# Two-layer modulated transformer with four attention kinds and an MLP

A Trainium2 kernel in Tile, and a series of changes to it. Each change is traced through the code, then its result is given.

`weave` interleaves two streams in each layer: `fill_stream` runs the projections (`in_a` to `in_d`) for coming units, while the attention generators (`at_a` to `at_d`) consume the units that are ready. Weights and activations are split into a rounded part and a remainder, and `gemm` sums three products of them in PSUM on TensorE. ScalarE and VectorE evacuate the banks and compute softmax, norms and gates, and `SY` starts the loads and the partition copies. The norms pack their mean squares into 32-partition quarters, form the reciprocal root in `finish`, and spread it back with matmuls against `spread`. All tiles come from tagged pools with a fixed `bufs`, and Tile derives the waits for their data from the tile accesses and the slot releases.

## The inputs

The reference program's inputs, by name, type and shape:

~~~text
x: float32 [1, 512, 1024]
c: float32 [1, 1024]
ctx: float32 [1, 256, 1024]
c_ctx: float32 [1024]
w_mod: float32 [2, 1024, 6144]
b_mod: float32 [2, 6144]
norm1_g: float32 [2, 1024]
norm2_g: float32 [2, 1024]
w_in: float32 [2, 1024, 3072]
w_out: float32 [2, 1024, 1024]
a_qnorm_g: float32 [2, 64]
a_knorm_g: float32 [2, 64]
a_sink: float32 [2, 4]
b_qnorm_g: float32 [2, 32]
b_knorm_g: float32 [2, 32]
b_lambda_q1: float32 [2, 32]
b_lambda_k1: float32 [2, 32]
b_lambda_q2: float32 [2, 32]
b_lambda_k2: float32 [2, 32]
b_subln_g: float32 [2, 64]
c_decay_fwd: float32 [2, 4]
c_decay_bwd: float32 [2, 4]
c_gn_g: float32 [2, 64]
d_qnorm_g: float32 [2, 64]
d_knorm_g: float32 [2, 64]
d_rpb: float32 [2, 4, 15, 31]
w_mlp1: float32 [2, 1024, 4096]
w_mlp2: float32 [2, 4096, 1024]
~~~

## The kernel

This version passes the check below. Parts that the changes do not touch are left out, as marked.

~~~python
import math
from contextlib import ExitStack
import numpy as np
import concourse.bass as bass
import concourse.tile as tile
from concourse import mybir
from concourse._compat import with_exitstack
F32 = mybir.dt.float32
F32R = mybir.dt.float32r
AF = mybir.ActivationFunctionType
OP = mybir.AluOpType
PSUM = bass.MemoryType.PSUM
D = 1024
NX = 512
NC_ = 256
NT = NX + NC_
DEPTH = 2
DFF = 4096
EPS = 1e-6
NEG = -1e30
KC = 8
SRC_COLS = {'a_q': 0, 'a_k': 256, 'a_v': 384, 'b_q': 512, 'b_k': 768, 'b_v': 1024,
# ... lines 23 to 25 left out
    def add(name, base, cols):
        t.append((name, [SRC_COLS[base] + c for c in cols]))
# ... lines 28 to 37 left out
TILES = in_tiles()
TIDX = {n: i for i, (n, _) in enumerate(TILES)}
COLS = ['n1'] * 8 + ['n2'] * 8 + ['bm'] * 48 + ['aq', 'ak', 'bq', 'bk', 'bs', 'cg', 'dq', 'dk']
CB = {'n1': 0, 'n2': 8, 'bm': 16}
for _i, _n in enumerate(COLS[64:]):
    CB[_n] = 64 + _i
NCOL = len(COLS)
PRE = ['ak', 'av']
LOADS = 'x0 x1 x2 x3 m0 x4 x5 x6 x7 w0 m1 m2 m3 w1 m4 m5 m6 m7'
AHEAD = 12
LAG = 1
TM = 1
RT = 'pt'
L0_0 = 0.35
L0_1 = 0.35
L0_2 = 0.45
L0_3 = 0.35
L0_4 = 0.3
L0_5 = 0.25
# ... lines 57 to 66 left out
MMB = 3
PTB = 2
PSB = 2
POB = 1
ZQ = 5
U3 = 20
MID = 14
WPRI = 80
PB = 8
PTS = 5
WR = 5
WB = 4
BOOST = 0
GRP = 3
# ... lines 81 to 88 left out
TAILC = 10000.0
MP = 7
ORDER = ['a0 b0 b1 c0 c1 d0 d1', 'a0 b0 b1 c0 c1 d0 d1']
def weave(units, ins, ats, cost_in, cost_at, tail, lead, boost):
    n = len(units)
    ready = {}
    def fill_stream():
        for i, (x, u) in enumerate(units):
            g = ins[x](u)
            done = 0
            try:
                while True:
                    done += next(g)
                    yield i + min(done / cost_in[x], 0.99)
            except StopIteration as e:
                ready[i] = e.value
            yield i + 1.0
        if tail is not None:
            done = 0
            for c in tail:
                done += c
                yield n + done / TAILC
        while True:
            yield 1e9
    fs = fill_stream()
    pos = 0.0
    for i, (x, u) in enumerate(units):
        while i not in ready:
            pos = next(fs)
        done = 0
        g = ats[x](u, *ready[i])
        while True:
            with boost():
                c = next(g, None)
            if c is None:
                break
            done += c
            f = min(done / cost_at[x], 1.0)
            goal = i + 1 + f + lead[i] * (1 - f) + lead[i + 1] * f
            while pos < goal:
                pos = next(fs)
    if tail is not None:
        for _ in tail:
            pass
@with_exitstack
def body(ctx: ExitStack, tc, A):
    nc = tc.nc
    V, S, G, T, SY = nc.vector, nc.scalar, nc.gpsimd, nc.tensor, nc.sync
    cons = ctx.enter_context(tc.tile_pool(name="cons", bufs=1))
    main = ctx.enter_context(tc.tile_pool(name="main", bufs=1))
    wp = ctx.enter_context(tc.tile_pool(name="wp", bufs=2))
    pp = ctx.enter_context(tc.tile_pool(name="pp", bufs=1, space=PSUM))
    dr = ctx.enter_context(tc.tile_pool(name="dr", bufs=1, space=bass.MemoryType.DRAM))
    cnt = [0]
    def nm(p):
        cnt[0] += 1
        return f"{p}{cnt[0]}"
    def psmm():
        return pp.tile([128, 512], F32, name=nm("mm"), tag="mm", bufs=MMB)
    def pst():
        return pp.tile([128, 512], F32, name=nm("pt"), tag="pt", bufs=PTB)
    def pso():
        return pp.tile([128, 512], F32, name=nm("po"), tag="po", bufs=POB)
    def pss():
        return pp.tile([128, 512], F32, name=nm("ps"), tag="ps", bufs=PSB)
    S.preload_act_table_set("natural_log_exp_and_others")
    ident = cons.tile([128, 128], F32, name="ident")
    SY.dma_start(out=ident, in_=A['ident'])
    gmean = {}
    for w in (128, 64, 32):
        t = cons.tile([128, 32], F32, name=f"gmean{w}")
# ... lines 160 to 164 left out
    spread = cons.tile([128, 4, 128], F32R, name="spread")
    isrest = cons.tile([128, 1], F32, name="isrest")
    with tc.tile_pool(name="sp0", bufs=1) as sp0:
        t = sp0.tile([128, 4, 128], F32, name="spread0")
        V.memset(t, 0.0)
        for j in range(4):
# ... lines 171 to 174 left out
            V.tensor_reduce(isrest[r], i1, axis=mybir.AxisListType.X, op=OP.add)
        S.activation(spread, t, AF.Copy)
    zcol = cons.tile([128, 1], F32, name="zcol")
    V.memset(zcol, 0.0)
    epsc = cons.tile([128, 1], F32, name="epsc")
    V.memset(epsc, EPS)
    colc = cons.tile([128, 2, NCOL], F32, name="colc")
    SY.dma_start(out=colc, in_=A['cols'])
    cc = cons.tile([128, 2, 8], F32, name="cc")
    SY.dma_start(out=cc, in_=A['cc'])
    rowb = cons.tile([128, 2, 12], F32, name="rowb")
    SY.dma_start(out=rowb, in_=A['rowb'][:, :, 0:12])
    ce = cons.tile([128, 2, 8], F32, name="ce")
# ... lines 188 to 190 left out
    silp = cons.tile([128, 48], F32, name="silp")
    V.memset(silp, 0.0)
    sil = silp[:, 0:16].rearrange("p (k v) -> p k v", v=2)
    V.tensor_tensor(sil.rearrange("p k v -> p v k"), ce, cc, op=OP.mult)
    sel4 = cons.tile([128, 2], F32, name="sel4")
    for i in range(4):
        V.tensor_copy(sel4[32 * i:32 * i + 32], ident[32 * i:32 * i + 32, 32 * i:32 * i + 2])
    ones = cons.tile([128, 32], F32, name="ones")
    V.memset(ones, 1.0)
    def rstd(ps, sq, n, w, rr, add=None):
        b = n // 4
        pm = ps[-1][0][:, 0:b]
        for j in range(4):
            pj = pm[32 * j:32 * j + 32]
            T.matmul(pj, lhsT=gmean[w], rhs=sq[:, b * j:b * j + b], start=True, stop=add is None)
            c = b * j
            while add is not None and c < b * j + b:
                i, e = c // 128, min(b * j + b, c // 128 * 128 + 128)
                T.matmul(pj[:, c - b * j:e - b * j], lhsT=add[:, 8 * i:8 * i + 32], rhs=ident[:, c - 128 * i:e - 128 * i],
                         start=False, stop=(e == b * j + b))
                c = e
        finish(pm, ps, sq, rr, add is None)
    def finish(pm, ps, sq, rr, eps=True):
        b = pm.shape[-1]
        q, e3 = sq[:, 0:b], sq[:, 256:256 + b]
        rsqrt([(pm, 0, b)], q, e3, b, eps)
        rr, hi = rr[:, 0:b], rr[:, 256:256 + b]
        S.activation(hi, q, AF.Copy)
        V.scalar_tensor_tensor(rr, q, isrest, hi.bitcast(F32), op0=OP.mult, op1=OP.subtract)
        base = ps[0][1]
        for j in range(4):
            for p, s, l in ps:
                c0, c1 = max(s - base, b * j), min(s - base + l, b * j + b)
                if c0 < c1:
                    T.matmul(p[:, c0 + base - s:c1 + base - s], lhsT=spread[:, j], rhs=rr[:, c0 - b * j:c1 - b * j], start=True, stop=True)
    def meansq(pm, sq, s, l, first, final):
        b = l // 4
        for j in range(4):
            T.matmul(pm[32 * j:32 * j + 32, 0:b], lhsT=gmean[128], rhs=sq[:, s + b * j:s + b * j + b], start=first, stop=final)
    def rsqrt(ps, sq, e3, n, eps=True):
        for ap, s, l in ps:
            S.activation(e3[:, s:s + l], ap, AF.Ln, bias=(epsc if eps else zcol)[0:ap.shape[0]])
        S.activation(e3[:, :n], e3[:, :n], AF.Exp, scale=-0.5)
        S.activation(sq[:, :n], e3[:, :n], AF.Square)
        for ap, s, l in ps:
            V.scalar_tensor_tensor(sq[:, s:s + l], ap, EPS if eps else 0.0, sq[:, s:s + l], op0=OP.add, op1=OP.mult)
        V.scalar_tensor_tensor(sq[:, :n], sq[:, :n], -3.0, e3[:, :n], op0=OP.add, op1=OP.mult)
    def split(src, hi, lo):
        S.activation(hi, src, AF.Copy)
        V.tensor_tensor(lo, src, hi.bitcast(F32), op=OP.subtract)
    def wload(src, k0=0, k1=8, dst=None):
        res = []
        for a in range(k0, k1, 4):
            n = min(4, k1 - a)
            r = wp.tile([128, 512], F32, name=nm("wr"), tag="wr", bufs=WR)[:, :128 * n]
            SY.dma_start(out=r, in_=src[:, 128 * a:128 * a + 128 * n])
            if dst is not None:
                hi, lo = dst
            else:
                hi = wp.tile([128, 512], F32R, name=nm("wh"), tag="wh", bufs=WB)
                lo = wp.tile([128, 512], F32R, name=nm("wl"), tag="wl", bufs=WB)
            with tc.high_priority(offset=WPRI):
                split(r, hi[:, :128 * n], lo[:, :128 * n])
            res += [(hi[:, 128 * k:128 * k + 128], lo[:, 128 * k:128 * k + 128]) for k in range(n)]
        return res
    xd = None
    def halves(n):
        r = [(0, 512)]
        if n > 512:
            r.append((512, n - 512))
        return r
    def drain(g):
        try:
            while True:
                next(g)
        except StopIteration as e:
            return e.value
    def gemm(w, act, parts):
        outs = [(psmm()[:, :l], s, l) for s, l in parts]
        for p, s, l in outs:
            n = len(act)
            for a in range(0, n, 4):
                for k in range(a, min(n, a + 4)):
                    T.matmul(p, lhsT=w[k][0], rhs=act[k][0][:, s:s + l], start=(k == 0), stop=False)
                    T.matmul(p, lhsT=w[k][0], rhs=act[k][1][:, s:s + l], start=False, stop=False)
                    if k % 2 == 1:
                        yield 4 * l * 0.43
                for k in range(a, min(n, a + 4)):
                    T.matmul(p, lhsT=w[k][1], rhs=act[k][0][:, s:s + l], start=False, stop=(k == n - 1))
                yield (min(n, a + 4) - a) * l * 0.43
        return outs
    def u3(p):
        return main.tile([128, 768], F32, name=nm(p), tag="u3", bufs=U3)
    def u3r(p):
        return main.tile([128, 768], F32R, name=nm(p), tag="u3", bufs=U3)
    def zq():
        return main.tile([128, 768], F32, name=nm("zq"), tag="zq", bufs=ZQ)
    def zm():
        return main.tile([128, 768], F32, name=nm("zm"), tag="zm", bufs=2)
    def mod_add(L, modc, p2, cs, n):
        V.tensor_tensor(modc[:, cs, :], p2[:, 0:2 * n].rearrange("p (j v) -> p j v", v=2),
                        colc[:, L, 16:64][:, cs].unsqueeze(2).to_broadcast([128, n, 2]), op=OP.add)
    def mod_mm(p, k, w):
        j = 32 * (k % 4)
        T.matmul(p[j:j + 32], lhsT=silp[:, 2 * k:2 * k + 32], rhs=w, start=(k < 4), stop=(k >= 4))
    def mod_cols(L, modc, p, p2, cs, n):
        row = zm()[:, 0:128 * n]
        S.activation(row, p, AF.Copy)
        for j in range(n):
            T.matmul(p2[:, 2 * j:2 * j + 2], lhsT=row[:, 128 * j:128 * j + 128], rhs=sel4, start=True, stop=True)
        mod_add(L, modc, p2, cs, n)
    def mods_first_load(pool, nb):
        res = []
        for a, l in ((0, 768), (768, 768), (1536, 512)):
            r = u3("w0") if nb % 2 else pool.tile([128, 768], F32, name=nm("w0"), tag="P", bufs=PB)
            SY.dma_start(out=r[:, :l], in_=A['wmod0'][nb, :, a:a + l])
            res += [r[:, c:c + 256] for c in range(0, l, 256)]
        return res
    def mods_first(modc, nb, w):
        p = pst()
        for k in range(8):
            mod_mm(p[:, 0:256], k, w[k])
        mod_cols(0, modc, p[:, 0:256], p[:, 256:260], slice(nb, nb + 9, 8), 2)
    def mods_pe(modc):
        for hb in range(12):
            r = []
            for kk in range(4):
                r.append(wp.tile([128, 512], F32, name=nm("wr"), tag="wr", bufs=WR))
# ... lines 319 to 326 left out
    def mods_dve(L, modc, blocks, pool):
        for nb in blocks:
            acc = pool.tile([128, 2, 512], F32, name=nm("acc"), tag="acc", bufs=1)
            for kk in range(4):
                for j in range(2):
                    r = pool.tile([128, 512], F32, name=nm("wm"), tag="wm", bufs=2)
# ... lines 333 to 357 left out
    def square(x, s, l):
        sq = zq()
        S.activation(sq[:, s:s + l], x[:, s:s + l], AF.Square)
        return sq
    def nacc():
        return u3("nacc")
    def gains(gs, modc, base, gcol, k, n):
        V.tensor_scalar(gs[:, k:k + n], modc[:, base + 8 + k:base + 8 + k + n, :], 1.0, -0.5, op0=OP.add, op1=OP.mult)
        V.tensor_tensor(gs[:, k:k + n], gs[:, k:k + n], gcol[:, k:k + n].unsqueeze(2).to_broadcast([128, n, 2]), op=OP.mult)
    def norm_stat(pm, y, s, l, pools=(pst, pst)):
        ps = [(f()[:, :b], a, b) for f, (a, b) in zip(pools, [(0, l)] if l < 512 else halves(l))]
        finish(pm[:, 0:l // 4], ps, zm(), main.tile([128, 768], F32R, name=nm("rr"), tag="zm", bufs=2))
        for p, a, b in ps:
            S.activation(y[:, s + a:s + a + b], p, AF.Copy)
        return y[:, s:s + l]
    def norm_chunk(h, k, x, y, gs, modc, base, s, l, v):
        c = slice(s, s + l)
        sh = modc[:, base + k, v:v + 1]
        u = zq()
        V.scalar_tensor_tensor(u[:, :l], x[:, c], gs[:, k, v:v + 1], y, op0=OP.mult, op1=OP.mult)
        S.activation(h[k][0][:, c], u[:, :l], AF.Identity, bias=sh)
        V.scalar_tensor_tensor(h[k][1][:, c], u[:, :l], sh, h[k][0][:, c].bitcast(F32), op0=OP.add, op1=OP.subtract)
    def norm_group(h, xts, y, gs, modc, base, s, l, v):
        for k in range(KC):
            norm_chunk(h, k, xts[k], y, gs, modc, base, s, l, v)
            yield
    def htile(p):
        return main.tile([128, 784], F32R, name=nm(p), tag="h", bufs=16)
    def htiles():
        return [(htile("hh"), htile("hl")) for _ in range(KC)]
    def gstile():
        return cons.tile([128, 8, 2], F32, name=nm("gs"), tag="gs", bufs=2)
    def mods_mlp(pool):
        yield from mods_dve(0, modcs[0], (10, 11), pool)
        yield from mods_dve(1, modcs[1], range(12), pool)
    LATCTX = [(0, 512, 0), (512, 256, 1)]
    modcs = [cons.tile([128, 48, 2], F32, name=f"modc{L}") for L in range(DEPTH)]
    for L in range(DEPTH):
# ... lines 396 to 402 left out
        ap_ = att.enter_context(tc.tile_pool(name=f"att{L}", bufs=1))
        if L == 0:
# ... lines 405 to 409 left out
            def load(what, i):
# ... lines 411 to 417 left out
                else:
                    for j, n in enumerate(PRE):
                        dst = None
                        if i == 1 and j % 2 == 0:
                            t = ap_.tile([128, 1024], F32R, name=nm("wg"), tag="grp", bufs=GRP)
                            dst = t[:, 0:512], t[:, 512:1024]
                        elif i == 1:
                            dst = [ap_.tile([128, 512], F32R, name=nm("wg"), tag="PT", bufs=PTS) for _ in range(2)]
                        pw[n] = pw.get(n, []) + wload(A['win'][0, TIDX[n]], 4 * i, 4 * i + 4, dst)
            def pre_gemm(k, names):
                ah, al = h[k]
                for n in names:
                    wh, wl = pw[n][k]
                    for p, s, l in pre[n]:
                        T.matmul(p, lhsT=wh, rhs=ah[:, s:s + l], start=(k == 0 and s == 0), stop=False)
                        T.matmul(p, lhsT=wh, rhs=al[:, s:s + l], start=False, stop=False)
                        T.matmul(p, lhsT=wl, rhs=ah[:, s:s + l], start=False, stop=(k == 7 and (s == 0 or n in PRE[1::2] + PRE[-1:])))
# ... lines 435 to 442 left out
            z, zr = zm(), main.tile([128, 768], F32R, name=nm("zr"), tag="zm", bufs=2)
# ... lines 444 to 467 left out
        def col(n):
            return cl[:, CB[n]:CB[n] + 1]
        gsc = cons.tile([128, 8], F32, name=nm("gsc"), tag="gsc", bufs=2)
        GI = {}
# ... lines 472 to 478 left out
        ls = cons.tile([128, 3], F32, name=nm("ls"), tag="ls", bufs=2)
# ... lines 480 to 484 left out
        nlam = cons.tile([128, 1], F32, name=nm("nlam"), tag="nlam", bufs=2)
        V.tensor_scalar(nlam, ls[:, 2:3], -1.0, None, op0=OP.mult)
        lg = cons.tile([128, 8], F32, name=nm("lg"), tag="lg", bufs=2)
        lsg_emit(nc, cons, nm, rb[:, 4:12], lg)
        nlg = cons.tile([128, 8], F32, name=nm("nlg"), tag="nlg", bufs=2)
        V.tensor_scalar(nlg, lg, -1.0, None, op0=OP.mult)
# ... lines 491 to 493 left out
        def oft(c):
            of[c] = u3("of")
            return of[c]
        def inproj(name, n):
            ntile[0] += 1
            if L == 0 and MP < ntile[0] <= MP + 12:
                next(modp)
            if name in pre:
                return pre.pop(name)
            return (yield from gemm(wload(A['win'][L, TIDX[name]]), h, halves(n)))
        def perm(ap):
            return ap[:, 0:512].rearrange("p (b r c) -> p r b c", b=4, r=8, c=16)
        def nat(ap):
            return ap.rearrange("p (r b c) -> p r b c", b=4, r=8, c=16)
        HALF = (slice(0, 64), slice(64, 128))
        def qstack(t, n):
            st = (u3r("qs"), u3r("qs"))
            for h, x in enumerate(st):
                a, b = HALF[h], HALF[1 - h]
                S.activation(x[a, :n], t[a, :n], AF.Copy)
                V.tensor_tensor(x[b, :n], t[a, :n], x[a, :n].bitcast(F32), op=OP.subtract)
            return st
        def kstack(t, n):
            st, lo = (u3r("ks"), u3r("ks")), (u3r("kl"), u3r("kl"))
            for h, (x, y) in enumerate(zip(st, lo)):
                a, b = HALF[h], HALF[1 - h]
                S.activation(x[a, :n], t[a, :n], AF.Copy)
                KCOPY(x[b, :n], x[a, :n])
                V.tensor_tensor(y[a, :n], t[a, :n], x[a, :n].bitcast(F32), op=OP.subtract)
                KCOPY(y[b, :n], y[a, :n])
            return st, lo
        def quarter(i):
            return slice(32 * i, 32 * i + 32)
        def stack32(t, n, order):
            parts = [main.tile([128, 768], F32R, name=nm("sp"), tag="zq", bufs=ZQ)[:, :n] for _ in range(2)]
            split(t[:, :n], *parts)
            st = [u3r("st") for _ in range(4)]
            for i, x in enumerate(st):
                for r, w in enumerate(order):
                    KCOPY(x[quarter(r), :n], parts[w][quarter(i)])
            return st
        def qstack32(t, n):
            return stack32(t, n, (0, 1, 0, 1))
        def kstack32(t, n):
            return stack32(t, n, (0, 0, 1, 1))
        def KCOPY(dst, src):
            SY.dma_start(out=dst.bitcast(F32), in_=src.bitcast(F32))
        def ropetab(kind):
            t = ap_.tile([128, 2, 512], F32, name=nm("rt"), tag="grp", bufs=GRP)
            SY.dma_start(out=t, in_=A['rope' + kind])
            return t
        def qk(out, name, n, G, tab=None, gc=None, mask=None, permute=False):
            ps = yield from inproj(name, n)
            sq, t = zq(), zq()
            for p, s, l in ps:
                if permute and s == 0:
                    S.activation(perm(sq), nat(p), AF.Square)
                else:
                    S.activation(sq[:, s:s + l], p, AF.Square)
            for p, s, l in ps:
                if tab is not None and s == 0:
                    S.activation(t[:, 0:512], p, AF.Copy, scale=gc)
                    sh = zq()
                    V.stream_shuffle(sh[:, 0:512], t[:, 0:512], mask)
                    V.tensor_tensor(t[:, 0:512], t[:, 0:512], tab[:, 0], op=OP.mult)
                    V.tensor_tensor(sh[:, 0:512], sh[:, 0:512], tab[:, 1], op=OP.mult)
                    V.tensor_tensor(t[:, 0:512], t[:, 0:512], sh[:, 0:512], op=OP.add)
                elif permute and s == 0:
                    S.activation(perm(t), nat(p), AF.Copy, scale=gc)
                else:
                    S.activation(t[:, s:s + l], p, AF.Copy, scale=gc)
            yield 0
            if RT != 'mm':
                ps = [((pst() if RT == 'pt' else pss())[:, :l], s, l) for s, l in halves(n)]
            rstd(ps, sq, n, 128 // G, main.tile([128, 768], F32R, name=nm("rr"), tag="zq", bufs=ZQ))
            yield n * 1.3
            for p, s, l in ps:
                V.tensor_tensor(t[:, s:s + l], t[:, s:s + l], p, op=OP.mult)
            r = out(t, n)
            yield 0
            return r
        def vt(name, permute=False):
            ps = yield from inproj(name, NT)
            raw = zq()
            for p, s, l in ps:
                if permute and s == 0:
                    S.activation(perm(raw), nat(p), AF.Copy)
                else:
                    S.activation(raw[:, s:s + l], p, AF.Copy)
            vv = ap_.tile([128, 2, 6, 128], F32R, name=nm("vv"), tag="v", bufs=2)
            for s, l in halves(NT):
                p = pst()
                j0, nj = s // 128, l // 128
                for j in range(nj):
                    T.transpose(p[:, 128 * j:128 * j + 128], raw[:, s + 128 * j:s + 128 * j + 128], ident)
                pv = p[:, :l].rearrange("p (j h c) -> p h j c", h=2, c=64)
                split(pv, vv[:, :, j0:j0 + nj, 0:64], vv[:, :, j0:j0 + nj, 64:128])
                yield l
            return vv
        def qkmm(o, q, k, h, qs, ks, keys_first):
            for i, part in enumerate(k):
                x, y = q[h][:, qs], part[h][:, ks]
                if keys_first:
                    x, y = y, x
                T.matmul(o, lhsT=x, rhs=y, start=(i == 0), stop=(i == 1))
        def pvmm(po, c0, l, vv, hh, t, ph, pl, start, stop):
            if stop:
                T.matmul(po[0:64, c0:c0 + l], lhsT=vv[:, hh, t, 0:64], rhs=pl, start=False, stop=False)
            T.matmul(po[:, c0:c0 + l], lhsT=vv[:, hh, t], rhs=ph, start=start, stop=stop)
            if not stop:
                T.matmul(po[0:64, c0:c0 + l], lhsT=vv[:, hh, t, 0:64], rhs=pl, start=False, stop=False)
        def evac_t(po, l):
            ev = ap_.tile([64, 512], F32, name=nm("ev"), tag="PT", bufs=PTS)
            S.activation(ev[:, :l], po[64:128, :l], AF.Copy)
            return ev
        def ptile():
            return ap_.tile([128, 768], F32, name=nm("P"), tag="P", bufs=PB)
        def smalls():
            return cons.tile([128, 16], F32, name=nm("sm"), tag="sm", bufs=8)
        def ptt():
            return (ap_.tile([128, 512], F32R, name=nm("pth"), tag="PT", bufs=PTS),
                    ap_.tile([128, 512], F32R, name=nm("ptl"), tag="PT", bufs=PTS))
        def rowmax(dst, src, init, acc):
            V.tensor_tensor_reduce(dst, src, zcol.to_broadcast([128, src.shape[-1]]), 1.0, init, OP.add, OP.max, acc)
        def band_pair(items, sinks):
            sm = smalls()
            psc = pss()
            res = []
            for i, (n, q, k, h, mask) in enumerate(items):
# ... lines 623 to 625 left out
            for i, (n, q, k, h, mask) in enumerate(items):
                win = [] if n >= 4 else [t for t in (n - 1, n, n + 1) if 0 <= t < 4]
                w = 128 * len(win)
                P = ptile()
                rowmax(P[:, w:w + 256], psc[:, 256 * i:256 * i + 256], NEG if sinks is None else sinks[:, i:i + 1], sm[:, i:i + 1])
                if w:
                    qs = slice(128 * n, 128 * n + 128)
                    ks = slice(128 * win[0], 128 * win[0] + w)
                    ps = pss()
                    qkmm(ps[:, :w], q, k, h, qs, ks, False)
                    V.tensor_tensor_reduce(P[:, :w], ps[:, :w], mask, 1.0, sm[:, i:i + 1], OP.add, OP.max, sm[:, 2 + i:3 + i])
                    yield 450
                res.append((P, win + [4, 5], w))
            ms = sm[:, 2:4] if res[0][2] else sm[:, 0:2]
            V.tensor_scalar(sm[:, 4:6], ms, -1.0, None, op0=OP.mult)
            for i, (P, _, w) in enumerate(res):
                S.activation(P[:, :w + 256], P[:, :w + 256], AF.Exp, bias=sm[:, 4 + i:5 + i], accum_out=sm[:, 6 + i:7 + i])
            if sinks is not None:
                V.tensor_tensor(sm[:, 10:12], sm[:, 4:6], sinks, op=OP.add)
                S.activation(sm[:, 10:12], sm[:, 10:12], AF.Exp)
# ... lines 646 to 655 left out
        def grptile():
            return ap_.tile([128, 1024], F32, name=nm("gp"), tag="grp", bufs=GRP)
        def in_a(_):
            tab = ropetab('A')
            k = yield from qk(kstack, 'ak', NT, 2, tab, GI['ak'], m16)
            v = yield from vt('av')
            q = []
            for r in range(2):
                q.append((yield from qk(qstack, f'aq{r}', nq, 2, tab, GI['aq'], m16)))
            return q, k, v
        def at_a(_, q, k, v):
# ... lines 667 to 670 left out
            for n in range(nblk):
                po = pso()
                for g in range(2):
# ... lines 674 to 677 left out
                    for i in range(0, len(kts), 2):
                        kk = kts[i:i + 2]
                        pt = pst()
                        for a in range(len(kk)):
                            for r in range(2):
                                T.transpose(pt[:, 256 * a + 128 * r:256 * a + 128 * r + 128],
                                            Ps[r][0][:, 128 * (i + a):128 * (i + a) + 128], ident)
                        pth, ptl = ptt()
                        l = 256 * len(kk)
                        split(pt[:, :l], pth[:, :l], ptl[:, :l])
                        for a, t in enumerate(kk):
                            cs = slice(256 * a, 256 * a + 256)
                            pvmm(po, 256 * g, 256, vv, g, t, pth[:, cs], ptl[:, cs], i + a == 0, i + a == len(kts) - 1)
                        yield 540 * len(kk)
                ev = evac_t(po, 512)
                for g in range(2):
                    for r in range(2):
                        c = 256 * g + 128 * r
                        V.tensor_tensor(o[r][64 * g:64 * g + 64, 128 * n:128 * n + 128], po[0:64, c:c + 128],
                                        ev[:, c:c + 128], op=OP.add)
        def headnorm(raw, n, add=None):
            sq = zm()
            S.activation(sq[:, :n], raw[:, :n], AF.Square)
            ps = [(pss()[:, :l], s, l) for s, l in halves(n)]
            rstd(ps, sq, n, 64, main.tile([128, 768], F32R, name=nm("rr"), tag="zm", bufs=2), add)
            return ps
        def in_b(u):
            if u == 0:
                tabs['b'] = ropetab('B')
            tab = tabs['b']
            k = yield from qk(kstack32, f'bk{u}', NT, 4, tab, GI['bk'], m8)
            v = yield from vt(f'bv{u}')
            q = yield from qk(qstack32, f'bq{u}', nq, 4, tab, GI['bq'], m8)
            return q, k, v
        def at_b(u, q, k, v):
            vv = v
            raw = oft(2 + u)
            l0 = cons.tile([128, 6, 2], F32, name=nm("l0"), tag="l0", bufs=2)
            for hh in range(2):
                rows = slice(64 * hh, 64 * hh + 64)
                for n2 in range(nblk // 2):
# ... lines 719 to 721 left out
                    for n in (2 * n2, 2 * n2 + 1):
                        sm = smalls()
                        qsl = slice(128 * n, 128 * n + 128)
                        Pj = [ptile() for _ in range(2)]
                        for a, b in ((512, 768), (0, 512))[:2 - lo_k // 512]:
                            ps = [pss()[:, :b - a] for _ in range(2)]
                            for jj in range(2):
                                T.matmul(ps[jj], lhsT=q[2 * hh + jj][:, qsl], rhs=k[2 * hh + jj][:, a:b], start=True, stop=True)
                            for jj in range(2):
                                rowmax(Pj[jj][:, a - lo_k:b - lo_k], ps[jj], NEG if a else sm[:, jj:jj + 1], sm[:, (0 if a else 2) + jj:(1 if a else 3) + jj])
# ... lines 732 to 743 left out
                    for i in range(0, len(kts), 2):
                        pt = pst()
                        for a in range(2):
                            for b in range(2):
                                T.transpose(pt[:, 256 * a + 128 * b:256 * a + 128 * b + 128],
                                            Ps[b][:, 128 * (i + a):128 * (i + a) + 128], ident)
                        pth, ptl = ptt()
                        split(pt, pth, ptl)
                        for a in range(2):
                            cs = slice(256 * a, 256 * a + 256)
# ... lines 754 to 756 left out
                    ev = evac_t(po, 256)
                    V.tensor_tensor(raw[rows, 256 * n2:256 * n2 + 256], po[0:64, 0:256], ev[:, 0:256], op=OP.add)
            lsq = cons.tile([128, 72], F32, name=nm("lsq"), tag="lsq", bufs=1)
            V.memset(lsq, EPS)
            for d in range(2):
                S.activation(lsq[:, 0:8 * nblk].rearrange("p (n d h c) -> p n d h c", d=2, h=2, c=2)[:, :, d],
                             l0[:, 0:nblk].unsqueeze(3).to_broadcast([128, nblk, 2, 2]), AF.Square, scale=EPS ** 0.5)
            for p, s, l in headnorm(raw, nq, lsq):
                V.scalar_tensor_tensor(raw[:, s:s + l], raw[:, s:s + l], GI['bs'], p, op0=OP.mult, op1=OP.mult)
        def cqk(out, name, n, sc):
            ps = yield from inproj(name, n)
            t = zq()
            for p, s, l in ps:
                S.activation(t[:, s:s + l], p, AF.Copy, scale=sc)
            return out(t, n)
        def ctables(hd):
            lf, nlb = lg[:, hd:hd + 1], nlg[:, 4 + hd:5 + hd]
            tb = grptile()
            tx = ap_.tile([128, 2, 512], F32, name=nm("tx"), tag="grp", bufs=GRP)
            SY.dma_start(out=tb[:, 0:896], in_=A['dd'][:, 0:896])
            SY.dma_start(out=tx.rearrange("p t i -> p (t i)"), in_=A['dd'][:, 896:1920])
            tn = zm()
            V.tensor_scalar(tn[:, 0:128], tb[:, 384:512], 0.0, lf, op0=OP.max, op1=OP.mult)
            V.tensor_scalar(tb[:, 384:512], tb[:, 384:512], 0.0, nlb, op0=OP.min, op1=OP.mult)
            V.tensor_tensor(tb[:, 384:512], tb[:, 384:512], tn[:, 0:128], op=OP.add)
            S.activation(tb[:, 384:512], tb[:, 384:512], AF.Exp)
# ... lines 783 to 785 left out
            for t in range(2):
                tw = zm()
                SY.dma_start(out=tw[:, 0:512], in_=A['dd'][:, 1920 + 512 * t:2432 + 512 * t])
                S.activation(tw[:, 0:512], tw[:, 0:512], AF.Exp, scale=nlb)
# ... lines 790 to 792 left out
        def in_c(u):
            k = yield from cqk(kstack, f'ck{u}', NT, 1.0)
            v = yield from vt(f'cv{u}')
            q = yield from cqk(qstack, f'cq{u}', nq, 0.125)
            ps = yield from inproj(f'cg{u}', nq)
            gt, ge = u3("gt"), zq()
            for p, s, l in ps:
                S.activation(ge[:, s:s + l], p, AF.Exp, scale=-1.0)
                S.activation(gt[:, s:s + l], p, AF.Copy)
            gr = zq()
            V.tensor_scalar(ge[:, :nq], ge[:, :nq], 1e30, 1.0, op0=OP.min, op1=OP.add)
            S.activation(gr[:, :nq], ge[:, :nq], AF.Ln)
            S.activation(gr[:, :nq], gr[:, :nq], AF.Exp, scale=-1.0)
            V.tensor_tensor(ge[:, :nq], ge[:, :nq], gr[:, :nq], op=OP.mult)
            V.scalar_tensor_tensor(ge[:, :nq], ge[:, :nq], -2.0, gr[:, :nq], op0=OP.add, op1=OP.mult)
            V.scalar_tensor_tensor(gt[:, :nq], gt[:, :nq], GI['cg'], ge[:, :nq], op0=OP.mult, op1=OP.mult)
            yield 0
            return q, k, v, gt, ctables(2 * u)
        def at_c(u, q, k, v, gt, nxt):
            vv = v
            raw = oft(4 + u)
            for hh in range(2):
                hd = 2 * u + hh
# ... lines 816 to 819 left out
                for part in range(1 if last else 2):
# ... lines 821 to 824 left out
                    for i, t in enumerate(kts):
                        p = pss()
                        ks = slice(128 * t, 128 * t + 128)
                        qkmm(p[:, :l], q, k, hh, qs, ks, True)
                        yield 2 * l * .43
                        if part == 0:
# ... lines 831 to 833 left out
                        P = ptile()
                        V.tensor_tensor(P[:, :l], p[:, :l], dk, op=OP.mult)
                        pth, ptl = ptt()
                        split(P[:, :l], pth[:, :l], ptl[:, :l])
                        pvmm(po, 0, l, vv, hh, t, pth[:, :l], ptl[:, :l], i == 0, i == len(kts) - 1)
                        yield 3 * l * .43
                    ev = evac_t(po, l)
                    V.tensor_tensor(raw[rows, qs], po[0:64, :l], ev[:, :l], op=OP.add)
            V.tensor_tensor(gt[:, :nq], gt[:, :nq], raw[:, :nq], op=OP.mult)
            for p, s, l in headnorm(raw, nq):
                V.tensor_tensor(raw[:, s:s + l], gt[:, s:s + l], p, op=OP.mult)
        def in_d(u):
            k = yield from qk(kstack, f'dk{u}', NT, 2, None, GI['dk'], None, True)
            v = yield from vt(f'dv{u}', True)
            q = yield from qk(qstack, f'dq{u}', nq, 2, None, GI['dq'], None, True)
            return q, k, v
        def at_d(u, q, k, v):
            vv = v
            od = oft(6 + u)
            for hh in range(2):
# ... lines 854 to 858 left out
                for n2 in range(nblk // 2):
# ... lines 860 to 876 left out
                    for gr in groups:
                        pt = pst()
                        l = 0
                        for t, has, off in gr:
                            for i, b in enumerate(has):
                                j = Pb[b][1].index(t)
                                T.transpose(pt[:, 128 * (off + i):128 * (off + i) + 128],
                                            Pb[b][0][:, 128 * j:128 * j + 128], ident)
                                l = 128 * (off + i) + 128
                        pth, ptl = ptt()
                        split(pt[:, :l], pth[:, :l], ptl[:, :l])
                        for t, has, off in gr:
                            cs = slice(128 * off, 128 * (off + len(has)))
# ... lines 890 to 900 left out
        def out_ac():
            osp = []
            for c in range(6):
                hi, lo = htile("oh"), htile("ol")
                split(of[c][:, :nq], hi[:, :nq], lo[:, :nq])
                osp.append((hi, lo))
            for m in range(8):
                xr = u3("xr")
                SY.dma_start(out=xr[:, :nq], in_=xsrc[:, m, :nq])
                ps = yield from gemm(wload(A['wout'][L, m], 0, 6), osp, halves(nq))
                xnew[m] = u3("x")
                for p, s, l in ps:
# ... lines 913 to 924 left out
        mp = mlp.enter_context(tc.tile_pool(name=f"mlp{L}", bufs=1))
        def midt(p):
            return mp.tile([128, 768], F32R, name=nm(p), tag="mid", bufs=MID)
# ... lines 928 to 953 left out
        finish(ms[:, 0:nq // 4], ps, zm(), main.tile([128, 768], F32R, name=nm("rr"), tag="zm", bufs=2))
        for p, s, l in ps:
            S.activation(y2[:, s:s + l], p, AF.Copy)
        if not last:
            xd = dr.tile([128, 8, 768], F32, name="xd")
        md = mods_mlp(mp) if L == 0 else iter(())
        pend = iter(())
        for Q in range(4):
            mid = []
            for f in range(8):
# ... lines 964 to 966 left out
                b1 = cons.tile([128, 2], F32, name=nm("b1"), tag="b1", bufs=4)
# ... lines 968 to 1012 left out
def lsg_emit(nc, pool, nm, src, dst):
    V, S = nc.vector, nc.scalar
    n = src.shape[-1]
    def t(p):
        return pool.tile([128, n], F32, name=nm(p), tag="lsg", bufs=8)
# ... lines 1018 to 1033 left out
def _consts():
# ... lines 1035 to 1038 left out
    def rope(dh, reps):
# ... lines 1040 to 1050 left out
        return np.ascontiguousarray(np.stack([np.tile(cos, (reps, 1)), np.tile(sin, (reps, 1))], 1))
# ... lines 1052 to 1063 left out
def _dbias_index():
    bad = 15 * 31
    qr, qc = np.arange(128) // 16, np.arange(128) % 16
    def blk(n, t):
        kr, kc = np.arange(128) // 16, np.arange(128) % 16 + 16 * t
        qcol = qc + 16 * n
        cs = np.clip(qcol - 8, 0, 48)
        dr = kr[None, :] - qr[:, None] + 7
        dc = np.clip(kc[None, :] - qcol[:, None] + 15, 0, 30)
        ok = (kc[None, :] >= cs[:, None]) & (kc[None, :] < cs[:, None] + 16)
        return np.where(ok, dr * 31 + dc, bad)
    return np.concatenate([blk(0, 0), blk(0, 1), blk(1, 0), blk(1, 1), blk(1, 2), blk(3, 2), blk(3, 3)], 1)
def _pack(inp):
# ... lines 1077 to 1105 left out
    for l in range(DEPTH):
# ... lines 1107 to 1109 left out
        for n, src, d in (('aq', 'a_qnorm_g', 64), ('ak', 'a_knorm_g', 64), ('bq', 'b_qnorm_g', 32), ('bk', 'b_knorm_g', 32)):
            v = g[src][l]
            cols[:, l, CB[n]] = np.tile(v, 128 // d)
        for n, src in (('bs', 'b_subln_g'), ('cg', 'c_gn_g'), ('dq', 'd_qnorm_g'), ('dk', 'd_knorm_g')):
            cols[:, l, CB[n]] = np.tile(g[src][l], 2)
# ... lines 1115 to 1123 left out
def kernel(**inputs):
# ... lines 1125 to 1128 left out
    for n, a in _pack(inputs).items():
        a = np.ascontiguousarray(a)
        arrays[f"in_{n}_dram"] = a
        A[n] = nc.dram_tensor(f"in_{n}_dram", a.shape, mybir.dt.from_np(a.dtype), kind="ExternalInput").ap()
    A['out'] = nc.dram_tensor("out_0_dram", (128, 8, NX), F32, kind="ExternalOutput").ap()
# ... lines 1134 to 1139 left out
~~~

## The check

Each version is built for the chip and then run in the instruction-level simulator with its race detector on. The run must end, and the outputs must be finite and agree with the reference within bounds. A version can fail by a data race (a PSUM bank conflict among them), a semaphore race, a deadlock, NaN or inf, wrong values, a read of memory that it has not written, or a refusal by the build. The simulator fills memory that was never written with NaN and refuses most reads of bytes that still belong to an earlier tile. Tile gives a tile its slot at its first write; tiles of one tag take their slots in the order in which the code first writes them, while other ready work may be reordered; a deadlock over slots is found when the kernel is built.

## Change 1, to the kernel above

~~~diff
--- before.py
+++ after.py
@@ -47,7 +47,6 @@
 AHEAD = 12
 LAG = 1
 TM = 1
-RT = 'pt'
 L0_0 = 0.35
 L0_1 = 0.35
 L0_2 = 0.45
@@ -112,6 +111,7 @@
             yield 1e9
     fs = fill_stream()
     pos = 0.0
+    late = iter(())
     for i, (x, u) in enumerate(units):
         while i not in ready:
             pos = next(fs)
@@ -197,9 +197,8 @@
         V.tensor_copy(sel4[32 * i:32 * i + 32], ident[32 * i:32 * i + 32, 32 * i:32 * i + 2])
     ones = cons.tile([128, 32], F32, name="ones")
     V.memset(ones, 1.0)
-    def rstd(ps, sq, n, w, rr, add=None):
+    def rstd(pm, sq, n, w, rr, add=None):
         b = n // 4
-        pm = ps[-1][0][:, 0:b]
         for j in range(4):
             pj = pm[32 * j:32 * j + 32]
             T.matmul(pj, lhsT=gmean[w], rhs=sq[:, b * j:b * j + b], start=True, stop=add is None)
@@ -209,20 +208,31 @@
                 T.matmul(pj[:, c - b * j:e - b * j], lhsT=add[:, 8 * i:8 * i + 32], rhs=ident[:, c - 128 * i:e - 128 * i],
                          start=False, stop=(e == b * j + b))
                 c = e
-        finish(pm, ps, sq, rr, add is None)
-    def finish(pm, ps, sq, rr, eps=True):
+        return compact(pm, sq, rr, add is None)
+    def compact(pm, sq, rr, eps=True):
         b = pm.shape[-1]
         q, e3 = sq[:, 0:b], sq[:, 256:256 + b]
         rsqrt([(pm, 0, b)], q, e3, b, eps)
-        rr, hi = rr[:, 0:b], rr[:, 256:256 + b]
+        rr, hi = rr[:, 0:b], rr[:, 192:192 + b]
         S.activation(hi, q, AF.Copy)
         V.scalar_tensor_tensor(rr, q, isrest, hi.bitcast(F32), op0=OP.mult, op1=OP.subtract)
+        return rr
+    def spread_rows(ps, rr):
+        b = rr.shape[-1]
         base = ps[0][1]
         for j in range(4):
             for p, s, l in ps:
                 c0, c1 = max(s - base, b * j), min(s - base + l, b * j + b)
                 if c0 < c1:
                     T.matmul(p[:, c0 + base - s:c1 + base - s], lhsT=spread[:, j], rhs=rr[:, c0 - b * j:c1 - b * j], start=True, stop=True)
+    def spread_part(p, s, l, rr):
+        b = rr.shape[-1]
+        for j in range(4):
+            c0, c1 = max(s, b * j), min(s + l, b * j + b)
+            if c0 < c1:
+                T.matmul(p[:, c0 - s:c1 - s], lhsT=spread[:, j], rhs=rr[:, c0 - b * j:c1 - b * j], start=True, stop=True)
+    def finish(pm, ps, sq, rr, eps=True):
+        spread_rows(ps, compact(pm, sq, rr, eps))
     def meansq(pm, sq, s, l, first, final):
         b = l // 4
         for j in range(4):
@@ -563,10 +573,10 @@
                 else:
                     S.activation(t[:, s:s + l], p, AF.Copy, scale=gc)
             yield 0
-            if RT != 'mm':
-                ps = [((pst() if RT == 'pt' else pss())[:, :l], s, l) for s, l in halves(n)]
-            rstd(ps, sq, n, 128 // G, main.tile([128, 768], F32R, name=nm("rr"), tag="zq", bufs=ZQ))
+            rr = rstd(ps[-1][0][:, 0:n // 4], sq, n, 128 // G, main.tile([128, 768], F32R, name=nm("rr"), tag="zq", bufs=ZQ))
             yield n * 1.3
+            ps = [(pst()[:, :l], s, l) for s, l in halves(n)]
+            spread_rows(ps, rr)
             for p, s, l in ps:
                 V.tensor_tensor(t[:, s:s + l], t[:, s:s + l], p, op=OP.mult)
             r = out(t, n)
@@ -695,12 +705,17 @@
                         c = 256 * g + 128 * r
                         V.tensor_tensor(o[r][64 * g:64 * g + 64, 128 * n:128 * n + 128], po[0:64, c:c + 128],
                                         ev[:, c:c + 128], op=OP.add)
-        def headnorm(raw, n, add=None):
-            sq = zm()
+        HB = pst
+        def headnorm(raw, n, add, out):
+            sq = ptile()
             S.activation(sq[:, :n], raw[:, :n], AF.Square)
-            ps = [(pss()[:, :l], s, l) for s, l in halves(n)]
-            rstd(ps, sq, n, 64, main.tile([128, 768], F32R, name=nm("rr"), tag="zm", bufs=2), add)
-            return ps
+            rr = rstd(HB()[:, 0:n // 4], sq, n, 64, cons.tile([128, 384], F32R, name=nm("rh"), tag="rh", bufs=1), add)
+            yield
+            yield
+            for s, l in halves(n):
+                p = HB()[:, :l]
+                spread_part(p, s, l, rr)
+                out(p, s, l)
         def in_b(u):
             if u == 0:
                 tabs['b'] = ropetab('B')
@@ -761,8 +776,9 @@
             for d in range(2):
                 S.activation(lsq[:, 0:8 * nblk].rearrange("p (n d h c) -> p n d h c", d=2, h=2, c=2)[:, :, d],
                              l0[:, 0:nblk].unsqueeze(3).to_broadcast([128, nblk, 2, 2]), AF.Square, scale=EPS ** 0.5)
-            for p, s, l in headnorm(raw, nq, lsq):
+            def out(p, s, l):
                 V.scalar_tensor_tensor(raw[:, s:s + l], raw[:, s:s + l], GI['bs'], p, op0=OP.mult, op1=OP.mult)
+            return headnorm(raw, nq, lsq, out)
         def cqk(out, name, n, sc):
             ps = yield from inproj(name, n)
             t = zq()
@@ -840,8 +856,9 @@
                     ev = evac_t(po, l)
                     V.tensor_tensor(raw[rows, qs], po[0:64, :l], ev[:, :l], op=OP.add)
             V.tensor_tensor(gt[:, :nq], gt[:, :nq], raw[:, :nq], op=OP.mult)
-            for p, s, l in headnorm(raw, nq):
+            def out(p, s, l):
                 V.tensor_tensor(raw[:, s:s + l], gt[:, s:s + l], p, op=OP.mult)
+            return headnorm(raw, nq, None, out)
         def in_d(u):
             k = yield from qk(kstack, f'dk{u}', NT, 2, None, GI['dk'], None, True)
             v = yield from vt(f'dv{u}', True)
~~~

The change turns `headnorm` into a generator returned by `at_b` and `at_c`, moves its tiles to `ptile`, `rh` and `pst`, and reuses the projection bank in `qk`. Two things are to be checked: whether `weave` runs the returned generator to its end before `out_ac` reads `of`, and whether `hi` at column 192 stays clear of `rr` in `compact`.

`at_c` contains `yield 2 * l * .43`, so it is a generator, and `return headnorm(raw, nq, None, out)` puts a fresh generator into the value of its `StopIteration`. `weave` steps the unit with `c = next(g, None)`, which turns the end into `None` and discards that value. The added `late = iter(())` is never assigned again, stepped or drained. Calling a generator function runs none of its lines, so `headnorm` issues no `rstd`, no `spread_part` and no call of `out`.

In `compact`, `b = n // 4` is at most 192, so `rr` lies in columns 0:192 and `hi` in 192:384. They do not meet and fit the 384 columns of `rh`.

The break is in `weave`. `at_c` leaves in `raw` the bare sums of `po` and `ev`, and the gate in `gt` and the norm reach `raw` only through `out`. `weave` steps `at_b` with the same call, so its norm and `GI['bs']` are lost too. `out_ac` splits `of[c][:, :nq]` for six `c`, 2 to 5 among them, and projects unnormalised, ungated rows into a wrong output.

Verdict: it gives wrong values.

Result: the version gave wrong values.

~~~text
output 0 (1, 512, 1024): relative error 4.555e+01 (under 2e-2 is asked for); farthest at (0, 192, 136): -5150.95654296875 for 12.696954727172852
~~~

## Change 2, to the kernel above

~~~diff
--- before.py
+++ after.py
@@ -112,21 +112,29 @@
             yield 1e9
     fs = fill_stream()
     pos = 0.0
+    late = iter(())
     for i, (x, u) in enumerate(units):
         while i not in ready:
             pos = next(fs)
         done = 0
         g = ats[x](u, *ready[i])
         while True:
-            with boost():
-                c = next(g, None)
-            if c is None:
+            try:
+                with boost():
+                    c = next(g)
+            except StopIteration as e:
+                for _ in late:
+                    pass
+                late = e.value or iter(())
                 break
+            next(late, None)
             done += c
             f = min(done / cost_at[x], 1.0)
             goal = i + 1 + f + lead[i] * (1 - f) + lead[i + 1] * f
             while pos < goal:
                 pos = next(fs)
+    for _ in late:
+        pass
     if tail is not None:
         for _ in tail:
             pass
@@ -197,9 +205,8 @@
         V.tensor_copy(sel4[32 * i:32 * i + 32], ident[32 * i:32 * i + 32, 32 * i:32 * i + 2])
     ones = cons.tile([128, 32], F32, name="ones")
     V.memset(ones, 1.0)
-    def rstd(ps, sq, n, w, rr, add=None):
+    def rstd(pm, sq, n, w, rr, add=None, out=None):
         b = n // 4
-        pm = ps[-1][0][:, 0:b]
         for j in range(4):
             pj = pm[32 * j:32 * j + 32]
             T.matmul(pj, lhsT=gmean[w], rhs=sq[:, b * j:b * j + b], start=True, stop=add is None)
@@ -209,20 +216,31 @@
                 T.matmul(pj[:, c - b * j:e - b * j], lhsT=add[:, 8 * i:8 * i + 32], rhs=ident[:, c - 128 * i:e - 128 * i],
                          start=False, stop=(e == b * j + b))
                 c = e
-        finish(pm, ps, sq, rr, add is None)
-    def finish(pm, ps, sq, rr, eps=True):
+        return compact(pm, sq, rr, add is None, out)
+    def compact(pm, sq, rr, eps=True, out=None):
         b = pm.shape[-1]
         q, e3 = sq[:, 0:b], sq[:, 256:256 + b]
         rsqrt([(pm, 0, b)], q, e3, b, eps)
-        rr, hi = rr[:, 0:b], rr[:, 256:256 + b]
+        rr, hi = rr[:, 0:b] if out is None else out[:, 0:b], rr[:, 256:256 + b]
         S.activation(hi, q, AF.Copy)
         V.scalar_tensor_tensor(rr, q, isrest, hi.bitcast(F32), op0=OP.mult, op1=OP.subtract)
+        return rr
+    def spread_rows(ps, rr):
+        b = rr.shape[-1]
         base = ps[0][1]
         for j in range(4):
             for p, s, l in ps:
                 c0, c1 = max(s - base, b * j), min(s - base + l, b * j + b)
                 if c0 < c1:
                     T.matmul(p[:, c0 + base - s:c1 + base - s], lhsT=spread[:, j], rhs=rr[:, c0 - b * j:c1 - b * j], start=True, stop=True)
+    def spread_part(p, s, l, rr):
+        b = rr.shape[-1]
+        for j in range(4):
+            c0, c1 = max(s, b * j), min(s + l, b * j + b)
+            if c0 < c1:
+                T.matmul(p[:, c0 - s:c1 - s], lhsT=spread[:, j], rhs=rr[:, c0 - b * j:c1 - b * j], start=True, stop=True)
+    def finish(pm, ps, sq, rr, eps=True):
+        spread_rows(ps, compact(pm, sq, rr, eps))
     def meansq(pm, sq, s, l, first, final):
         b = l // 4
         for j in range(4):
@@ -565,7 +583,7 @@
             yield 0
             if RT != 'mm':
                 ps = [((pst() if RT == 'pt' else pss())[:, :l], s, l) for s, l in halves(n)]
-            rstd(ps, sq, n, 128 // G, main.tile([128, 768], F32R, name=nm("rr"), tag="zq", bufs=ZQ))
+            spread_rows(ps, rstd(ps[-1][0][:, 0:n // 4], sq, n, 128 // G, main.tile([128, 768], F32R, name=nm("rr"), tag="zq", bufs=ZQ)))
             yield n * 1.3
             for p, s, l in ps:
                 V.tensor_tensor(t[:, s:s + l], t[:, s:s + l], p, op=OP.mult)
@@ -695,12 +713,17 @@
                         c = 256 * g + 128 * r
                         V.tensor_tensor(o[r][64 * g:64 * g + 64, 128 * n:128 * n + 128], po[0:64, c:c + 128],
                                         ev[:, c:c + 128], op=OP.add)
-        def headnorm(raw, n, add=None):
-            sq = zm()
+        def headnorm(raw, n, add, out):
+            sq = zq()
             S.activation(sq[:, :n], raw[:, :n], AF.Square)
-            ps = [(pss()[:, :l], s, l) for s, l in halves(n)]
-            rstd(ps, sq, n, 64, main.tile([128, 768], F32R, name=nm("rr"), tag="zm", bufs=2), add)
-            return ps
+            rr = rstd(pss()[:, 0:n // 4], sq, n, 64, main.tile([128, 768], F32R, name=nm("rr"), tag="zq", bufs=ZQ), add,
+                      cons.tile([128, 192], F32R, name=nm("rh"), tag="rh", bufs=1))
+            yield
+            yield
+            for s, l in halves(n):
+                p = pss()[:, :l]
+                spread_part(p, s, l, rr)
+                out(p, s, l)
         def in_b(u):
             if u == 0:
                 tabs['b'] = ropetab('B')
@@ -761,8 +784,9 @@
             for d in range(2):
                 S.activation(lsq[:, 0:8 * nblk].rearrange("p (n d h c) -> p n d h c", d=2, h=2, c=2)[:, :, d],
                              l0[:, 0:nblk].unsqueeze(3).to_broadcast([128, nblk, 2, 2]), AF.Square, scale=EPS ** 0.5)
-            for p, s, l in headnorm(raw, nq, lsq):
+            def out(p, s, l):
                 V.scalar_tensor_tensor(raw[:, s:s + l], raw[:, s:s + l], GI['bs'], p, op0=OP.mult, op1=OP.mult)
+            return headnorm(raw, nq, lsq, out)
         def cqk(out, name, n, sc):
             ps = yield from inproj(name, n)
             t = zq()
@@ -840,8 +864,9 @@
                     ev = evac_t(po, l)
                     V.tensor_tensor(raw[rows, qs], po[0:64, :l], ev[:, :l], op=OP.add)
             V.tensor_tensor(gt[:, :nq], gt[:, :nq], raw[:, :nq], op=OP.mult)
-            for p, s, l in headnorm(raw, nq):
+            def out(p, s, l):
                 V.tensor_tensor(raw[:, s:s + l], gt[:, s:s + l], p, op=OP.mult)
+            return headnorm(raw, nq, None, out)
         def in_d(u):
             k = yield from qk(kstack, f'dk{u}', NT, 2, None, GI['dk'], None, True)
             v = yield from vt(f'dv{u}', True)
~~~

The change has `weave` step `headnorm` as a deferred generator during the next unit, with scratch in `zq` and the result in a single-buffered `rh` tile. Two things are to be checked: whether each `rh` is fully read by `spread_part` before the next `headnorm` writes it, and whether the five `zq` slots serve `headnorm` beside the tiles `qk` and `in_c` hold.

`weave` keeps one pending generator. At the `StopIteration` of a unit, `for _ in late:` runs the old one to its end, and only then is `late = e.value or iter(())` set. The new one starts at a later `next(late, None)` or in a drain. In code order every `spread_part` call on one `rh` therefore precedes the next write of that tag, and Tile holds this write until the single slot is released. `headnorm` ends at its third step. `ORDER` puts `d0 d1` last, so the one from `c1` ends within `d0`, and there `goal` passes `n`, where `fill_stream` turns to `tail`, once `f` plus the lead passes 1. `b` is at most 768 // 4 = 192, the width of `rh`.

`headnorm` takes `sq` and `rr` from `zq`. Both are last read by the `V.scalar_tensor_tensor` in `compact`, ahead of the first `yield`, so neither outlives that step. The fill then stands at a yield of its own: `qk` holds `sq` and `t` at its first `yield 0` and `t` at `yield n * 1.3`, `vt` holds `raw`, and `in_c` has finished with `ge` and `gr`. Two and two make four of `ZQ = 5`. Between yields `qk` peaks at three, such as `t` with the two parts of `stack32`. The `pss` banks of `headnorm` are each read in the step that writes them, so it needs one of `PSB = 2` beside the `p` of `at_c` or the `psc` of `band_pair`.

Verdict: it passes the check.

Result: the version passed the check.

## Change 3, on top of change 2

~~~diff
--- before.py
+++ after.py
@@ -47,7 +47,6 @@
 AHEAD = 12
 LAG = 1
 TM = 1
-RT = 'pt'
 L0_0 = 0.35
 L0_1 = 0.35
 L0_2 = 0.45
@@ -581,10 +580,10 @@
                 else:
                     S.activation(t[:, s:s + l], p, AF.Copy, scale=gc)
             yield 0
-            if RT != 'mm':
-                ps = [((pst() if RT == 'pt' else pss())[:, :l], s, l) for s, l in halves(n)]
-            spread_rows(ps, rstd(ps[-1][0][:, 0:n // 4], sq, n, 128 // G, main.tile([128, 768], F32R, name=nm("rr"), tag="zq", bufs=ZQ)))
+            rr = rstd(ps[-1][0][:, 0:n // 4], sq, n, 128 // G, main.tile([128, 768], F32R, name=nm("rr"), tag="zq", bufs=ZQ))
             yield n * 1.3
+            ps = [(pst()[:, :l], s, l) for s, l in halves(n)]
+            spread_rows(ps, rr)
             for p, s, l in ps:
                 V.tensor_tensor(t[:, s:s + l], t[:, s:s + l], p, op=OP.mult)
             r = out(t, n)
~~~

The change has `qk` write its statistics into the projection's last bank and allocate its `pst` tiles after the yield, just before `spread_rows`. Two things are to be checked: whether `rstd` writing `ps[-1]` leaves intact any data still needed from that bank, and whether `rr`, held in `zq` across the yield, leaves slots for the `zq` tiles of a deferred `headnorm`.

Ahead of the first `yield 0`, `qk` reads every part of `ps` twice, for the squares and for `t`. `rstd` then writes `ps[-1][0][:, 0:n // 4]`: 192 of 256 columns for `n` = 768, 128 of 512 for 512. Tile orders these matmuls after the reads. For `ak` in layer 0 the parts come from `pre`. The Trainium skill's page on PSUM states that a group's first matmul clears written bits over its bank and quadrants but no data, so finished columns beside the slice keep their values. In `qk`, `spread_rows` writes fresh `pst` banks only.

At `yield n * 1.3`, `qk` holds `t` and `rr`, because `sq` was last read in `compact`. A `headnorm` stepped there takes its own `sq` and `rr`, which makes four of `ZQ = 5`. Both are last read in its `compact`, before its first `yield`, and what it keeps lies in `rh`, so it holds no `zq` slot when the fill resumes. After the yield `rr` ends with `spread_rows`, and `t` with the two parts of `stack32` makes three.

Verdict: it passes the check.

Result: the version passed the check.
